# A change to a kernel

A Trainium2 kernel in raw Bass. Each change is traced through the code before it is run; then its result is given, and at the end why.

## The inputs

From the reference program:

~~~python
D_MODEL = 1024
BATCH = 1
SEQ = 256
DEPTH = 1
CHUNK = 64
CONV_W = D_MODEL // 2
CONV_K = 3
N_HEADS = 8
HEAD_DIM = 64
ATT_W = N_HEADS * HEAD_DIM
IDX_HEADS = 4
IDX_DIM = 64
IDX_TOPK = 256
IDX_SCALE = (IDX_HEADS * IDX_DIM) ** -0.5
SPLIT_SIZES = (CONV_W, CONV_W, CONV_W,
               ATT_W, ATT_W, ATT_W,
               IDX_HEADS * IDX_DIM, IDX_DIM, IDX_HEADS,
               D_MODEL, D_MODEL)
IN_W = sum(SPLIT_SIZES)
N_EXPERTS = 32
TOP_K = 4
D_FF = D_MODEL
SWIGLU_LIMIT = 7.0
SWIGLU_ALPHA = 1.702
EXPERT_BLOCK = 256
EPS = 1e-6
kernel_name = 'hybrid_conv_dsa_moe_adaln_block'
_drawn_inputs = setup_inputs
def setup_inputs(seed: int = 0) -> dict:
    key = jax.random.key(seed)
    ks = jax.random.split(key, 20)
    f32 = jnp.float32
    def dense(k, shape, fan_in):
        return jax.random.normal(k, shape, f32) * fan_in ** -0.5
    def gain(k, shape):
        return 1.0 + 0.1 * jax.random.normal(k, shape, f32)
    def bias(k, shape, s):
        return s * jax.random.normal(k, shape, f32)
    L = DEPTH
    return {
        'x': jax.random.normal(ks[0], (BATCH, SEQ, D_MODEL), f32),
        'c': jax.random.normal(ks[1], (BATCH, D_MODEL), f32),
        'w_ada': dense(ks[2], (L, D_MODEL, 6 * D_MODEL), D_MODEL),
        'b_ada': bias(ks[3], (L, 6 * D_MODEL), 0.02),
        'norm1_g': gain(ks[4], (L, D_MODEL)),
        'w_in': dense(ks[5], (L, D_MODEL, IN_W), D_MODEL),
        'conv_w': dense(ks[6], (L, CONV_K, CONV_W), CONV_K),
        'q_norm_g': gain(ks[7], (L, HEAD_DIM)),
        'k_norm_g': gain(ks[8], (L, HEAD_DIM)),
        'w_conv_out': dense(ks[9], (L, CONV_W, D_MODEL), CONV_W),
        'w_attn_out': dense(ks[10], (L, ATT_W, D_MODEL), ATT_W),
        'w_o': dense(ks[11], (L, D_MODEL, D_MODEL), D_MODEL),
        'norm2_g': gain(ks[12], (L, D_MODEL)),
        'w_router': dense(ks[13], (L, D_MODEL, N_EXPERTS), D_MODEL),
        'b_router': bias(ks[14], (L, N_EXPERTS), 0.01),
        'w_gate_up': dense(ks[15], (L, N_EXPERTS, D_MODEL, 2 * D_FF), D_MODEL),
        'b_gate_up': bias(ks[16], (L, N_EXPERTS, 2 * D_FF), 0.02),
        'w_down': dense(ks[17], (L, N_EXPERTS, D_FF, D_MODEL), D_FF),
        'b_down': bias(ks[18], (L, N_EXPERTS, D_MODEL), 0.02),
    }
def setup_inputs(seed=0):
    import zlib
    import numpy as np
    out = dict(_drawn_inputs(seed))
    spreads = {}
    factors = {'q_norm_g': 3.949, 'k_norm_g': 4.021, 'b_router': 3.2, 'b_gate_up': 8.0, 'b_down': 8.0}
    for name, (base, spread) in spreads.items():
        noise = np.random.default_rng([zlib.crc32(name.encode()), seed]).standard_normal(out[name].shape)
        drawn = base * np.exp(spread * noise) if base else spread * noise
        out[name] = __import__('jax').numpy.asarray(drawn.astype(out[name].dtype))
    for name, factor in factors.items():
        out[name] = (out[name] * factor).astype(out[name].dtype)
    return out
~~~

## The kernel

This version passes the check below. Parts that the changes do not touch are left out, as marked.

~~~python
from contextlib import ExitStack
import concourse.bass as bass
from concourse import mybir
F32 = mybir.dt.float32
BF16 = mybir.dt.bfloat16
I32 = mybir.dt.int32
U32 = mybir.dt.uint32
ALU = mybir.AluOpType
ACT = mybir.ActivationFunctionType
AX_X = mybir.AxisListType.X
P = 128
D = 1024
T = 256
NT = T // P
KC = D // P
# ... lines 16 to 25 left out
SLOTS = 64
# ... lines 27 to 32 left out
BANK = 512
RING = 9
FRONT_RING = 6
SLOT = 4096
XIN, GB, GC, Q, K, V, QI, KI, WI, GA, GBR = 0, 512, 1024, 1536, 2048, 2560, 3072, 3328, 3392, 3396, 4420
# ... lines 38 to 57 stand in the diff
        def sb(name, shape, dt=F32):
            return ctx.enter_context(nc.sbuf_tensor(name, shape, dt))
        def sem(name):
            return ctx.enter_context(nc.semaphore(name))
        ps = ctx.enter_context(nc.psum_tensor("ps", [P, 8, BANK], F32))
        ring = sb("ring", [P, RING, SLOT])
        xs = sb("xs", [P, NT, D])
        modacc = sb("modacc", [P, 2, D])
        featT = sb("featT", [P, 2048])
        work = sb("work", [P, 4096])
# ... lines 68 to 70 left out
        g2_row = sb("g2_row", [P, D])
        prod = sb("prod", [P, BANK])
        iota = sb("iota", [P, T])
        ident = sb("ident", [P, P])
        ones = sb("ones", [P, P])
        before = sb("before", [P, P], BF16)
# ... lines 77 to 80 left out
        wr = sb("wr", [P, KC, EXPERTS])
# ... lines 82 to 86 left out
        ov = ring[:, FRONT_RING:RING, :].rearrange("p s n -> p (s n)")
        xn = ov[:, 0:2048].rearrange("p (i n) -> p i n", i=NT)
        sgA = ov[:, 0:2048].rearrange("p (d t) -> p d t", t=T)
        sgB = ov[:, 2048:4096].rearrange("p (d t) -> p d t", t=T)
        q_tok = ov[:, 4096:5120].rearrange("p (i n) -> p i n", i=NT)
        k_tok = ov[:, 5120:6144].rearrange("p (i n) -> p i n", i=NT)
        v_tok = ov[:, 6144:7168].rearrange("p (i n) -> p i n", i=NT)
        yA = ov[:, 4096:5120].rearrange("p (c t) -> p c t", t=T)
        qT = ov[:, 7168:8192].rearrange("p (c t) -> p c t", t=T)
        kT = ov[:, 8192:9216].rearrange("p (c t) -> p c t", t=T)
        qiT = ov[:, 9216:9728].rearrange("p (c t) -> p c t", t=T)
        kiT = ov[:, 9728:9984]
        gains = ov[:, 9984:10112].rearrange("p (a d) -> p a d", a=2)
        xinS = ov[:, 10112:11136].rearrange("p (c t) -> p c t", t=T)
        conv_u = ov[:, 11136:12168].rearrange("p (c t) -> p c t", t=T + 2)
# ... lines 102 to 105 left out
        h2T = featT[:, :].rearrange("p (i k t) -> p i k t", i=NT, k=KC)
        relu = work[:, 0:1024].rearrange("p (b h t) -> p b h t", b=2, h=2)
        yB = work[:, 0:1024].rearrange("p (c t) -> p c t", t=T)
        score = work[:, 1024:1536].rearrange("p (i s) -> p i s", i=NT)
        am = work[:, 1536:2048].rearrange("p (i s) -> p i s", i=NT)
        sq = work[:, 2048:2560]
        lg = work[:, 2048:3072].rearrange("p (b h s) -> p b h s", b=2, h=2)
        pT = work[:, 3072:4096].rearrange("p (b h s t) -> p b h s t", b=2, h=2, s=2)
# ... lines 114 to 120 stand in the diff
        gT = prod[0:EXPERTS, 0:T]
        xg = featT[:, 0:512]
        xg_o = featT[:, 512:1024]
        glu = featT[:, 1024:1536]
        sig = featT[:, 1536:2048]
        lin = work[:, 0:512]
        act_v = work[:, 512:1024]
        actT = work[:, 1024:1536]
        y = work[:, 1536:2048]
# ... lines 130 to 135 left out
        silu_c = vec[:, 0:8]
# ... lines 137 to 141 left out
        rstd = vec[:, 42:44]
# ... lines 143 to 150 left out
        hit = prod[:, 0:256].rearrange("p (i k e) -> p i k e", i=NT, k=ROUTE)
        hit_g = prod[:, 0:256].rearrange("p (i k e) -> p i k e", i=NT, k=ROUTE)
        mask = prod[:, 256:320].rearrange("p (i e) -> p i e", i=NT)
# ... lines 154 to 159 stand in the diff
        gains_in = sem("gains_in")
        down_bias_in = sem("down_bias_in")
        gu_bias_in = sem("gu_bias_in")
        bias_steps = sem("bias_steps")
# ... lines 164 to 167 left out
        rows_out = sem("rows_out")
        sig_c_done = sem("sig_c_done")
        silu_done = sem("silu_done")
# ... lines 171 to 176 stand in the diff
        mod1_ready = sem("mod1_ready")
        hT_dve = sem("hT_dve")
        hT_act = sem("hT_act")
# ... lines 180 to 197 left out
        pv_done = sem("pv_done")
# ... lines 199 to 249 left out
        def slot(item):
            return ring[:, ITEM[item] % FRONT_RING, :]
        def wait_landed(eng, item):
            i = ITEM[item]
            eng.wait_ge(landed[i % FRONT_RING], 16 * (i // FRONT_RING + 1))
# ... lines 255 to 262 left out
        def _(sp):
            sp.dma_start(rows[0:8, :], c.rearrange("b (k p) -> (b k) p", p=P)).then_inc(rows_in, 16)
            sp.dma_start(rows[8:16, :], norm1_g.rearrange("b (k p) -> (b k) p", p=P)).then_inc(rows_in, 16)
            sp.dma_start(rows[16:28, :], conv_w.rearrange("b j (k p) -> (b j k) p", p=P)).then_inc(rows_in, 16)
            sp.dma_start(ada_bias, b_ada.rearrange("b (k n) -> (b k) n", n=BANK)).then_inc(rows_in, 16)
            sp.dma_start(xs[:], x[0].rearrange("(i p) n -> p i n", p=P)).then_inc(x_in, 16)
            for i, (kind, n) in enumerate(STREAM):
# ... lines 270 to 276 stand in the diff
                    src, m = w_ada[0, :, n * BANK:(n + 1) * BANK], BANK
                elif kind == "in":
                    at, m = IN_BLOCK[n]
                    src = w_in[0, :, at:at + m]
                elif kind == "conv_out":
                    src, m = w_conv_out[0], D
                elif kind == "attn_out":
                    src, m = w_attn_out[0], D
                else:
                    src, m = w_o[0, n * 512:(n + 1) * 512, :], D
                k = src.shape[0] // P
                sp.dma_start(ring[:, i % FRONT_RING, 0:k * m].rearrange("p (k m) -> p k m", m=m),
# ... lines 289 to 291 left out
            def load_expert(first, group):
                for q in range(6):
                    n = 6 * first + q
                    s = n % RING
# ... lines 296 to 302 stand in the diff
                        sp.wait_ge(w_used, FRONT_PE + 18 * group + n - RING + 1)
                    e = first + 3 * group
                    if q < 4:
# ... lines 306 to 310 left out
                    sp.dma_start(dst, src).then_inc(landed[s], 16)
                if first == 0:
                    sp.wait_ge(merged, 4)
            turns(sp, load_expert)
            for i in range(NT):
                sp.wait_ge(fin_ready, i + 1)
                sp.dma_start(out[0, i * P:(i + 1) * P, :], xs[:, i, :]).then_inc(out_done, 16)
            sp.wait_ge(out_done, 16 * NT)
        @block.gpsimd
        def _(pool):
            pool.memset(ident[:], 0.0).then_inc(consts, 1)
            pool.memset(ones[:], 1.0).then_inc(consts, 1)
# ... lines 323 to 330 left out
            pool.affine_select(out=before[:], in_=ones_b[:], compare_op=ALU.is_gt, fill=0.0, base=0,
                               pattern=[[1, P]], channel_multiplier=-1).then_inc(consts, 1)
            for r in range(3):
# ... lines 334 to 356 stand in the diff
                pool.tensor_tensor(h2[:, i, :], h2[:, i, :], part[0][:, i, :], ALU.subtract).then_inc(rest0, 1)
                pool.wait_ge(rest0, i + 1)
                pool.wait_ge(part1, i + 1)
                pool.wait_ge(x1_ready, 4)
                pool.tensor_tensor(part[2][:, i, :], h2[:, i, :], part[1][:, i, :], ALU.subtract)\
                    .then_inc(parts_ready, 1)
        @block.scalar
        def _(act):
            n_step = [0]
            def step(ins):
                n_step[0] += 1
                ins.then_inc(act_step, 1)
                act.wait_ge(act_step, n_step[0])
            act.wait_ge(rows_out, 1)
            act.activation(sig_c, small[:, 0:8], ACT.Sigmoid).then_inc(sig_c_done, 1)
            act.wait_ge(x_in, 16)
            for i in range(NT):
                act.activation(featT[:, 0:D], xs[:, i, :], ACT.Square, accum_out=ms[:, i:i + 1]).then_inc(sumsq1, 1)
# ... lines 375 to 380 stand in the diff
                act.activation(hT[:, k, :], ps[:, k // 2, (k % 2) * T:(k % 2 + 1) * T], ACT.Identity, bias=sh1[:, k:k + 1],
                               scale=a1[:, k:k + 1]).then_inc(hT_act, 1)
            act.dma_start(wr[:], w_router[0].rearrange("(k p) e -> p k e", p=P)).then_inc(small_in, 16)
# ... lines 384 to 387 left out
            def job_copy(name, dst, func=ACT.Copy, scale=1.0):
                j = JOB[name]
                act.wait_ge(job_done, j + 1)
                act.activation(dst, ps[:, 4 + j % 2, :], func, scale=scale).then_inc(bank_read[j % 2], 1)
            def fold(ap):
                return ap.rearrange("p c t -> p (c t)")
            job_copy("qi", fold(qiT))
            j = JOB["kiwi"]
            act.wait_ge(job_done, j + 1)
            step(act.activation(kiT, ps[:, 5, 0:T], ACT.Copy))
            act.activation(vec[:, 32:40], ps[:, 5, T:T + 8], ACT.Copy, scale=IDX_SCALE).then_inc(bank_read[1], 1)
# ... lines 399 to 414 left out
            for n, dst in enumerate((qT, qT, kT, kT)):
                act.wait_ge(qk_T, n + 1)
                act.activation(dst[:, :, (n % 2) * P:(n % 2) * P + P], ps[:, n, :].rearrange("p (c t) -> p c t", c=4),
                               ACT.Copy).then_inc(qkT_ready, 1)
# ... lines 419 to 424 left out
            def probs_T_copy(u):
                n = u // 4 + 1
                act.wait_ge(probs_T, u + 1)
                if u >= 2:
                    act.wait_ge(pv_done, u - 1)
                act.activation(pT[:, u % 2, :, 0:n, :],
                               ps[:, 6, :].rearrange("p (h s t) -> p h s t", h=2, s=2)[:, :, 0:n, :],
                               ACT.Copy).then_inc(pT_ready, 1)
            def pv_copy(u):
                i, hp = u // 4, u % 4
# ... lines 435 to 443 stand in the diff
                    job_copy(name, fold(sgA[:, 2 * n:2 * n + 2, :]), ACT.Sigmoid)
                elif name[:-1] == "gB":
                    job_copy(name, fold(sgB[:, 2 * n:2 * n + 2, :]), ACT.Sigmoid)
                elif name in ("mod4", "mod5"):
                    job_copy(name, g1_row[:, (n - 4) * BANK:(n - 3) * BANK])
                elif name in ("mod6", "mod7"):
                    job_copy(name, sh2_row[:, (n - 6) * BANK:(n - 5) * BANK])
                elif name in ("mod10", "mod11"):
                    job_copy(name, g2_row[:, n * BANK:(n + 1) * BANK])
                k = j - FIRST_UNIT_JOB
                if k >= 2 and k % 2 == 0 and k // 2 - 1 < UNITS:
                    pv_copy(k // 2 - 1)
                if k % 2 == 1 and k // 2 < UNITS:
                    probs_T_copy(k // 2)
                if k % 2 == 0 and k // 2 < UNITS:
                    softmax_exp(k // 2)
            act.wait_ge(pv_done, UNITS)
            act.dma_start(bd, b_down[0]).then_inc(down_bias_in, 16)
            def square_sum(i):
                act.wait_ge(x1_ready, 2 * i + 2)
                act.activation(h2[:, i, :], xs[:, i, :], ACT.Square, accum_out=ms[:, i:i + 1]).then_inc(sumsq2, 1)
            def root(i):
                act.wait_ge(ms2_done, i + 1)
                act.activation(rstd[:, i:i + 1], ms[:, i:i + 1], ACT.Sqrt).then_inc(std2_done, 1)
            def h2T_copy(i):
                act.wait_ge(h2_T, i + 1)
                act.wait_ge(job_done, len(JOBS))
                act.activation(h2T[:, i, 4:8, :], ps[:, 2 * i + 1, :].rearrange("p (k t) -> p k t", k=4), ACT.Copy)\
# ... lines 472 to 479 stand in the diff
            square_sum(0)
            root(0)
# ... lines 482 to 491 left out
            def evacuate_gather(sems, dst, v):
                act.wait_ge(sems[2], v)
                act.activation(dst, ps[:, AUX, :], ACT.Copy).then_inc(sems[3], 1)
            def gate_sigmoid(sems, v):
                act.wait_ge(sems[5], v)
                act.activation(sig, glu, ACT.Sigmoid, scale=ALPHA).then_inc(sems[8], 1)
            def evacuate_transposes(sems, dst, v):
                act.wait_ge(sems[10], v)
                act.activation(actT, ps[:, GLU, :], ACT.Copy).then_inc(sems[11], 1)
                act.activation(dst, ps[:, LIN, 0:T], ACT.Copy).then_inc(sems[12], 1)
# ... lines 502 to 522 left out
        def _(dve):
            n_step = [0]
            def step(ins):
# ... lines 526 to 546 stand in the diff
            dve.wait_ge(sig_c_done, 1)
            dve.wait_ge(rows_out, 1)
            dve.tensor_tensor(silu_c, small[:, 0:8], sig_c, ALU.mult).then_inc(silu_done, 1)
            dve.wait_ge(silu_done, 1)
# ... lines 551 to 561 stand in the diff
                                     op1=ALU.mult).then_inc(mod1_ready, 1)
            dve.wait_ge(mod1_ready, 1)
            dve.wait_ge(xT_done, 1)
            for k in range(4):
                dve.tensor_scalar(hT[:, k, :], ps[:, k // 2, (k % 2) * T:(k % 2 + 1) * T], a1[:, k:k + 1], sh1[:, k:k + 1], ALU.mult,
                                  ALU.add).then_inc(hT_dve, 1)
            for i in range(NT):
# ... lines 569 to 571 left out
                step(dve.tensor_scalar(s, relu[:, 0, 0, 0:w], wi[:, i, 0:1], None, ALU.mult))
                for h in range(1, IDX_HEADS):
                    ins = dve.scalar_tensor_tensor(out=s, in0=relu[:, h % 2, h // 2, 0:w], scalar=wi[:, i, h:h + 1],
                                                   in1=s, op0=ALU.mult, op1=ALU.add)
                    if h < IDX_HEADS - 1:
                        step(ins)
                ins.then_inc(score_done, 1)
                dve.wait_ge(score_done, i + 1)
                step(dve.memset(score[0:CHUNK, i, w - CHUNK:w], NEG))
                for r in range(TOPK // 8):
                    step(dve.max(top8, s))
                    step(dve.match_replace(s, top8, s, TAKEN))
                dve.tensor_scalar(am[:, i, 0:w], s, (NEG + TAKEN) / 2, UNSEEN, ALU.is_gt, ALU.mult)\
                   .then_inc(mask_ready, 1)
            for n, (name, src) in enumerate((("q0", q_tok), ("q1", q_tok), ("k0", k_tok), ("k1", k_tok))):
                j = JOB[name]
                dve.wait_ge(bank_read[j % 2], j // 2 + 1)
                step(dve.tensor_tensor(sq, src[:, n % 2, :], src[:, n % 2, :], ALU.mult))
                step(dve.tensor_reduce(hs[:, 8 * n:8 * n + 8], sq.rearrange("p (h d) -> p h d", h=HEADS), AX_X, ALU.add))
            dve.tensor_scalar(hs[:], hs[:], 1.0 / HD, EPS, ALU.mult, ALU.add).then_inc(head_ms, 1)
            dve.wait_ge(head_std, 1)
            step(dve.reciprocal(hs[:], hs[:]))
            dve.wait_ge(gains_in, 32)
            for n, src in enumerate((q_tok, q_tok, k_tok, k_tok)):
                v = src[:, n % 2, :].rearrange("p (h d) -> p h d", h=HEADS)
                step(dve.tensor_tensor(v, v, hs[:, 8 * n:8 * n + 8].unsqueeze(2).broadcast_to([P, HEADS, HD]), ALU.mult))
                dve.tensor_tensor(v, v, gains[:, n // 2, :].unsqueeze(1).broadcast_to([P, HEADS, HD]), ALU.mult)\
                   .then_inc(qk_normed, 1)
            def softmax_max(u):
# ... lines 601 to 604 left out
                dve.scalar_tensor_tensor(out=lg[:, b, :, 0:w], in0=ps[:, 2 * b:2 * b + 2, 0:w], scalar=HD ** -0.5,
                                         in1=am[:, i, 0:w].unsqueeze(1).broadcast_to([P, 2, w]), op0=ALU.mult,
                                         op1=ALU.add).then_inc(logits_read, 1)
# ... lines 608 to 610 left out
            def softmax_scale(u):
                w, b = P * (u // 4 + 1), u % 2
                dve.wait_ge(exp_done, 2 * u + 2)
                step(dve.reciprocal(row_sum[:, b, :], row_sum[:, b, :]))
                dve.tensor_tensor(lg[:, b, :, 0:w], lg[:, b, :, 0:w],
                                  row_sum[:, b, :].unsqueeze(2).broadcast_to([P, 2, w]), ALU.mult)\
                   .then_inc(probs_ready, 1)
            def conv(n):
                j = JOB[f"gc{n}"]
                dve.wait_ge(job_done, j + 1)
                jx = JOB[f"xin{n}"]
                dve.wait_ge(bank_read[jx % 2], jx // 2 + 1)
                dve.tensor_tensor(conv_u[:, 2 * n:2 * n + 2, 2:T + 2],
                                  ps[:, 4 + j % 2, :].rearrange("p (c t) -> p c t", c=2),
                                  xinS[:, 2 * n:2 * n + 2, :], ALU.mult).then_inc(bank_read[j % 2], 1)
# ... lines 626 to 628 left out
                for cc in (2 * n, 2 * n + 1):
                    step(dve.tensor_scalar(yA[:, cc, :], conv_u[:, cc, 0:T], small[:, 16 + cc:17 + cc], None, ALU.mult))
                    for tap in (1, 2):
                        step(dve.scalar_tensor_tensor(out=yA[:, cc, :], in0=conv_u[:, cc, tap:T + tap],
                                                      scalar=small[:, 16 + 4 * tap + cc:17 + 4 * tap + cc],
                                                      in1=yA[:, cc, :], op0=ALU.mult, op1=ALU.add))
            for name in JOBS[FIRST_UNIT_JOB:JOB["pa0"]]:
# ... lines 636 to 665 stand in the diff
                dve.wait_ge(job_done, j + 1)
                dve.wait_ge(bank_read[jg % 2], jg // 2 + 1)
# ... lines 668 to 673 stand in the diff
                s = sgB[:, 2 * n:2 * n + 2, :].rearrange("p c t -> p (c t)")
                m = mT[:, 2 * n:2 * n + 2, :].rearrange("p c t -> p (c t)")
                dve.wait_ge(job_done, j + 1)
                dve.wait_ge(bank_read[jg % 2], jg // 2 + 1)
                dve.tensor_tensor(s, ps[:, 4 + j % 2, :], s, ALU.mult).then_inc(bank_read[j % 2], 1)
                dve.wait_ge(bank_read[j % 2], j // 2 + 1)
                dve.tensor_tensor(m, m, s, ALU.add).then_inc(merged, 1)
            dve.wait_ge(bank_read[1], JOB["mod5"] // 2 + 1)
            def residual(n):
                i, half = n // 2, n % 2
                j = JOB[f"wo{n}"]
                cols = slice(half * BANK, (half + 1) * BANK)
# ... lines 686 to 688 left out
                dve.tensor_tensor(prod[:], ps[:, 4 + j % 2, :], g1_row[:, cols], ALU.mult).then_inc(bank_read[j % 2], 1)
                dve.wait_ge(bank_read[j % 2], j // 2 + 1)
                dve.tensor_tensor(xs[:, i, cols], xs[:, i, cols], prod[:], ALU.add).then_inc(x1_ready, 1)
            def norm2_ms(i):
                dve.wait_ge(sumsq2, i + 1)
                dve.tensor_scalar(ms[:, i:i + 1], ms[:, i:i + 1], 1.0 / D, EPS, ALU.mult, ALU.add).then_inc(ms2_done, 1)
            def norm2_rows(i):
                dve.wait_ge(std2_done, i + 1)
                step(dve.reciprocal(rstd[:, i:i + 1], rstd[:, i:i + 1]))
                step(dve.scalar_tensor_tensor(out=h2[:, i, :], in0=xs[:, i, :], scalar=rstd[:, i:i + 1], in1=a2_row[:],
                                              op0=ALU.mult, op1=ALU.mult))
                dve.tensor_tensor(h2[:, i, :], h2[:, i, :], sh2_row[:], ALU.add).then_inc(h2_ready, 1)
            def h2T_copy(i):
                dve.wait_ge(h2_T, i + 1)
                dve.wait_ge(job_done, len(JOBS))
# ... lines 704 to 706 left out
            def route(i):
                dve.wait_ge(router_done, i + 1)
                step(dve.tensor_copy(lr[:, i, :], ps[:, AUX + i, 0:EXPERTS]))
                step(dve.max(rt[:, 8 * i:8 * i + 8], lr[:, i, :]))
                dve.tensor_scalar(rt[:, 24 + i:25 + i], rt[:, 8 * i:8 * i + 1], -1.0, None, ALU.mult)\
                   .then_inc(top_ready, 1)
                step(dve.max_index(idx8[:, i, :], rt[:, 8 * i:8 * i + 8], lr[:, i, :]))
                step(dve.tensor_copy(idxf[:, i, :], idx8[:, i, 0:ROUTE]))
                step(dve.tensor_tensor(hit[:, i], iota[:, 0:EXPERTS].unsqueeze(1).broadcast_to([P, ROUTE, EXPERTS]),
                                       idxf[:, i, :].unsqueeze(2).broadcast_to([P, ROUTE, EXPERTS]), ALU.is_equal))
                step(dve.tensor_reduce(mask[:, i, :], hit[:, i].rearrange("p k e -> p e k"), AX_X, ALU.add))
# ... lines 718 to 732 left out
            step(dve.scalar_tensor_tensor(out=rank[:], in0=ps[:, GLU, 0:NT * EXPERTS].rearrange("p (i e) -> p i e", i=NT),
                                          scalar=1.0, in1=mask, op0=ALU.add, op1=ALU.mult))
            step(dve.tensor_scalar(rank[:], rank[:], -1.0, None, ALU.add))
            def build_onehot(sems, e, lo):
                for i in range(NT):
                    ins = dve.tensor_scalar(onehot[:, i, :], iota[:, lo], rank[:, i, bass.ds(e, 1)], None, ALU.is_equal)
                ins.then_inc(sems[0], 1)
            def build_scatter(sems, e, lo):
                for i in range(NT):
                    ins = dve.tensor_scalar(sg[:, i], iota[:, lo].unsqueeze(1).broadcast_to([P, 2, SLOTS]),
                                            rank[:, i, bass.ds(e, 1)], gate[:, i, bass.ds(e, 1)], ALU.is_equal, ALU.mult)
# ... lines 744 to 746 left out
            def swiglu(sems, v):
# ... lines 748 to 752 left out
                dve.scalar_tensor_tensor(out=lin, in0=lin, scalar=1.0, in1=glu, op0=ALU.add, op1=ALU.mult)\
# ... lines 754 to 756 left out
                dve.tensor_tensor(act_v, lin, sig, ALU.mult).then_inc(sems[9], 1)
# ... lines 758 to 762 left out
            step(dve.tensor_copy(counts[:], ps[0:1, GLU, NT * EXPERTS:(NT + 1) * EXPERTS]))
# ... lines 764 to 767 left out
            step(dve.reciprocal(rt[:, 26:28], rt[:, 26:28]))
            for i in range(NT):
                step(dve.tensor_scalar(rt[:, 16 + 4 * i:20 + 4 * i], rt[:, 16 + 4 * i:20 + 4 * i], rt[:, 26 + i:27 + i],
                                       None, ALU.mult))
                step(dve.tensor_tensor(hit_g[:, i], hit[:, i],
                                       rt[:, 16 + 4 * i:20 + 4 * i].unsqueeze(2).broadcast_to([P, ROUTE, EXPERTS]),
                                       ALU.mult))
                dve.tensor_reduce(gate[:, i, :], hit_g[:, i].rearrange("p k e -> p e k"), AX_X, ALU.add)\
# ... lines 776 to 779 left out
            def expert(first, group):
# ... lines 781 to 786 left out
                with dve.If(count > SLOTS):
                    with dve.Fori(1, T // SLOTS) as p:
                        with dve.If(count > p * SLOTS):
                            v = dve.snap(more) + 1
                            lo = bass.ds(p * SLOTS, SLOTS)
                            buffers_free()
                            build_onehot(more_sems, e, lo)
                            build_scatter(more_sems, e, lo)
# ... lines 795 to 810 left out
            for i in range(NT):
                for half in range(2):
                    cols = slice(half * BANK, (half + 1) * BANK)
                    step(dve.tensor_tensor(prod[:], ps[:, 2 * i + half, :], g2_row[:, cols], ALU.mult))
                    ins = dve.tensor_tensor(xs[:, i, cols], xs[:, i, cols], prod[:], ALU.add)
                    if half == 0:
                        step(ins)
# ... lines 818 to 820 left out
        def _(pe):
# ... lines 822 to 824 left out
            def feature_job(name, cols, item, src=hT, kc=KC, m=BANK):
                j = JOB[name]
                wait_bank(j)
                wait_landed(pe, item)
                w = slot(item)[:, 0:kc * m].rearrange("p (k m) -> p k m", m=m)
# ... lines 830 to 839 left out
            pe.wait_ge(xn_ready, 2)
            for k in range(KC):
                for i in range(NT):
# ... lines 843 to 855 stand in the diff
            pe.wait_ge(hT_dve, 4)
            pe.wait_ge(hT_act, 4)
            used = [0]
            block_last = {"kiwi": ("in", "idx"), "q1": ("in", "q"), "k1": ("in", "k"), "v1": ("in", "v"),
                          "xin1": ("in", "xin"), "gc1": ("in", "gc"), "gb1": ("in", "gb"), "ga1": ("in", "ga0"),
                          "ga3": ("in", "ga1"), "gB1": ("in", "gB0"), "gB3": ("in", "gB1"), "pa3": ("conv_out", 0),
                          "pb3": ("attn_out", 0)}
            def release(name):
                if name in block_last:
                    assert PE_ITEMS[used[0]] == block_last[name]
                    used[0] += 1
                    pe.wait_ge(job_done, JOB[name] + 1)
                    pe.nop().then_inc(w_used, 1)
            def job(name):
                j = JOB[name]
                bank = ps[:, 4 + j % 2, :]
                n = int(name[-1]) if name[-1].isdigit() else 0
                if name == "qi":
                    finish(feature_job(name, (0, P), item=("in", "idx"), m=GA - QI))
                elif name == "kiwi":
                    wait_bank(j)
                    w = slot(("in", "idx"))[:, 0:KC * (GA - QI)].rearrange("p (k m) -> p k m", m=GA - QI)
                    for half in range(2):
                        for k in range(KC):
                            pe.matmul(bank[64 * half:64 * half + 64, 0:T], w[:, k, KI - QI:KI - QI + 64], hT[:, k, :],
                                      start=(k == 0), stop=(k == KC - 1), skip_group_check=True)
                    for i in range(NT):
                        for k in range(KC):
                            ins = pe.matmul(bank[:, T + 4 * i:T + 4 * i + 4], hT[:, k, i * P:(i + 1) * P],
                                            w[:, k, WI - QI:WI - QI + 4], start=(k == 0), stop=(k == KC - 1),
                                            skip_group_check=True)
                    finish(ins)
                elif name[0] in "qkv":
# ... lines 889 to 891 left out
                    w = slot(item).rearrange("p (k m) -> p k m", m=BANK)
                    for k in range(KC):
                        ins = pe.matmul(bank, hT[:, k, n * P:(n + 1) * P], w[:, k, :], start=(k == 0), stop=(k == KC - 1))
                    finish(ins)
                elif name[:-1] in ("xin", "gc", "gb"):
                    finish(feature_job(name, (2 * n * P, (2 * n + 1) * P), item=("in", name[:-1])))
                elif name[:-1] in ("ga", "gB"):
                    m = n % 2
                    finish(feature_job(name, (2 * m * P, (2 * m + 1) * P), item=("in", f"{name[:-1]}{n // 2}")))
# ... lines 901 to 907 stand in the diff
                                    start=False, stop=True)
                    finish(ins)
                    if b % 2:
                        pe.wait_ge(job_done, j + 1)
                        pe.nop().then_inc(mod_summed, 1)
                elif name[:2] in ("pa", "pb"):
                    if name == "pa0":
                        pe.wait_ge(bank_read[0], JOB["gb0"] // 2 + 1)
                        pe.wait_ge(bank_read[1], JOB["gb1"] // 2 + 1)
                    if name == "pb0":
                        pe.wait_ge(yB_ready, UNITS)
                    finish(feature_job(name, (2 * n * P, (2 * n + 1) * P), src=yA if name[1] == "a" else yB, kc=4,
                                       item=("conv_out", 0) if name[1] == "a" else ("attn_out", 0), m=D))
                else:
                    i, half = n // 2, n % 2
                    wait_bank(j)
                    if n == 0:
                        pe.wait_ge(merged, 4)
                        wait_landed(pe, ("w_o", 0))
                        wait_landed(pe, ("w_o", 1))
                    for k in range(KC):
                        w = slot(("w_o", k // 4)).rearrange("p (k m) -> p k m", m=D)
                        ins = pe.matmul(bank, mT[:, k, i * P:(i + 1) * P], w[:, k % 4, half * BANK:(half + 1) * BANK],
                                        start=(k == 0), stop=(k == KC - 1))
                    finish(ins)
                release(name)
            job("qi")
            job("kiwi")
            pe.wait_ge(bank_read[0], 1)
            pe.wait_ge(bank_read[1], 1)
            for i in range(NT):
                w = P * (i + 1)
                for h in range(IDX_HEADS):
                    half = slice(64 * (h % 2), 64 * (h % 2) + 64)
                    ins = pe.matmul(ps[:, 2 * i + h % 2, (h // 2) * T:(h // 2) * T + w], qiT[half, h // 2, i * P:(i + 1) * P],
                                    kiT[half, 0:w], start=True, stop=True, skip_group_check=True)
                ins.then_inc(dots_done, 1)
            for name in ("q0", "q1", "k0", "k1", "v0", "v1"):
# ... lines 946 to 952 left out
            def logits(u):
# ... lines 954 to 959 left out
                for h in range(2):
                    half = slice(64 * h, 64 * h + 64)
                    ins = pe.matmul(ps[:, 2 * b + h, 0:w], qT[half, hp, i * P:(i + 1) * P], kT[half, hp, 0:w],
# ... lines 963 to 974 left out
            def values(u):
# ... lines 976 to 979 left out
                if u == 0:
                    pe.wait_ge(bank_read[1], JOB["v1"] // 2 + 1)
# ... lines 982 to 987 left out
                ins.then_inc(pv_done, 1)
            for name in JOBS[FIRST_UNIT_JOB:JOB["wo3"]]:
                job(name)
                k = JOB[name] - FIRST_UNIT_JOB
                if k >= 2 and k % 2 == 0 and k // 2 - 1 < UNITS:
                    values(k // 2 - 1)
                if k % 2 == 1 and k // 2 < UNITS:
                    probs_transpose(k // 2)
                if k % 2 == 0 and k // 2 < UNITS:
                    logits(k // 2)
            def turn_h2(i):
                pe.wait_ge(h2_ready, i + 1)
                for k in range(KC):
# ... lines 1001 to 1003 left out
            def router(i):
# ... lines 1005 to 1007 left out
                for k in range(KC):
                    pe.matmul(o, h2T[:, i, k, :], wr[:, k, :], start=(k == 0), stop=False)
                pe.matmul(o, ones[0:1, :], br[:], start=False, stop=True).then_inc(router_done, 1)
            turn_h2(0)
            job("wo3")
            pe.wait_ge(job_done, len(JOBS))
# ... lines 1014 to 1019 left out
            for i in range(NT):
                for half in range(2):
                    pe.matmul(ps[:, 2 * i + half, :], zeros_b[:], ones_b[0:1, 0:1].broadcast_to([1, BANK]), start=True,
# ... lines 1023 to 1034 left out
            def down_biases():
                pe.wait_ge(gT_ready, 1)
                pe.wait_ge(down_bias_in, 16)
                for i in range(NT):
                    for half in range(2):
                        pe.matmul(ps[:, 2 * i + half, :], gT[:, i * P:(i + 1) * P], bd[:, half * BANK:(half + 1) * BANK],
                                  start=False, stop=False, skip_group_check=True)
            def gather(sems, v):
                pe.wait_ge(sems[0], v)
                for k in range(KC):
# ... lines 1045 to 1055 left out
            def gate_up(sems, src, first, group, main):
                for j in range(2):
                    for bank, at in ((GLU, 0), (LIN, FF)):
                        pe.matmul(ps[64 * j:64 * j + 64, bank, :], pick_e[0:96, :],
                                  bias3[:, at + j * BANK:at + (j + 1) * BANK], start=True, stop=False,
                                  skip_group_check=True)
                for k in range(KC):
                    w = wait_sixth(first, group, k // 2) if k % 2 == 0 else w
                    for bank, at in ((GLU, 0), (LIN, FF)):
                        for j in range(2):
                            o = (k % 2) * 2 * FF + at + j * BANK
                            ins = pe.matmul(ps[64 * j:64 * j + 64, bank, :], src[:, k * SLOTS:(k + 1) * SLOTS],
                                            w[:, o:o + BANK], start=False, stop=(k == KC - 1), skip_group_check=True)
                    if main and k % 2 and k < KC - 1:
# ... lines 1070 to 1079 left out
            def down(sems, bank, first, group, main, v):
                pe.wait_ge(sems[11], v)
                for half in range(2):
                    w = wait_sixth(first, group, 4 + half).rearrange("p (k m) -> p k m", m=D)
                    for k in range(4):
                        for j in range(2):
                            ins = pe.matmul(ps[64 * j:64 * j + 64, bank, :],
                                            actT[:, k * P + half * SLOTS:k * P + (half + 1) * SLOTS],
                                            w[:, k, j * BANK:(j + 1) * BANK], start=(half == 0 and k == 0),
                                            stop=(half == 1 and k == 3), skip_group_check=True)
                    if main and half == 0:
# ... lines 1091 to 1097 left out
                        ins = pe.matmul(ps[:, 2 * i + j, :], rows_t[64 * j:64 * j + 64, i * P:(i + 1) * P],
                                        src[64 * j:64 * j + 64, :], start=False, stop=last, skip_group_check=True)
                return ins
# ... lines 1101 to 1107 stand in the diff
                e = pe.snap(first + 3 * group)
                count = pe.value_load(counts[0:1, bass.ds(e, 1)])
                def operands_ready():
# ... lines 1111 to 1143 left out
_INS = ['x', 'c', 'w_ada', 'b_ada', 'norm1_g', 'w_in', 'conv_w', 'q_norm_g', 'k_norm_g', 'w_conv_out', 'w_attn_out',
        'w_o', 'norm2_g', 'w_router', 'b_router', 'w_gate_up', 'b_gate_up', 'w_down', 'b_down']
# ... lines 1146 to 1160 left out
~~~

## The check

Each version is built for the chip and then run in the instruction-level simulator with its race detector on. The run must end, and the outputs must be finite and agree with the reference within bounds. A version can fail by a data race, a semaphore race, a deadlock, NaN or inf, wrong values, a read of memory that it has not written, or a refusal by the build. The simulator fills memory that was never written with NaN and refuses most reads of bytes that still belong to an earlier tile.

## Change 1, to the kernel above

~~~diff
--- before.py
+++ after.py
@@ -38,20 +38,25 @@
 IN_BLOCK = {"xin": (XIN, 512), "gb": (GB, 512), "gc": (GC, 512), "q": (Q, 512), "k": (K, 512), "v": (V, 512),
             "idx": (QI, GA - QI), "ga0": (GA, 512), "ga1": (GA + 512, 512), "gB0": (GBR, 512), "gB1": (GBR + 512, 512)}
 ADA = [("ada", b) for b in range(12)]
-STREAM = (ADA[0:4] + [("in", n) for n in ("idx", "q", "k", "v", "xin")] + ADA[4:6] + [("in", "gc"), ("in", "gb")]
-          + ADA[6:8] + [("in", "ga0"), ("in", "ga1")] + ADA[8:10] + [("in", "gB0"), ("in", "gB1")] + ADA[10:12]
-          + [("conv_out", 0), ("attn_out", 0), ("w_o", 0), ("w_o", 1)])
+STREAM = (ADA[0:4] + [("in", n) for n in ("idx", "q", "k", "v", "xin")]
+          + [ADA[4], ("in", "gc"), ADA[5], ("in", "gb"), ADA[6], ("in", "ga0"), ADA[7], ("in", "ga1"),
+             ADA[8], ("in", "gB0"), ADA[9], ("in", "gB1"), ADA[10], ("conv_out", 0), ADA[11], ("attn_out", 0),
+             ("w_o", 0), ("w_o", 1)])
+EARLY_K = 4
+ADA_HALF = ["xin0", "xin1", "gc0", "gc1", "gb0", "gb1", "ga0", "ga1", "ga2", "ga3", "gB0", "gB1", "gB2", "gB3"]
 ITEM = {item: i for i, item in enumerate(STREAM)}
 PE_ITEMS = [item for item in STREAM if item[0] != "ada"]
 FRONT_PE = len(PE_ITEMS)
 FRONT_USES = [len([i for i in range(len(STREAM)) if i % FRONT_RING == s]) for s in range(FRONT_RING)] \
     + [0] * (RING - FRONT_RING)
-JOBS = (["qi", "kiwi", "q0", "q1", "k0", "k1", "v0", "v1", "xin0", "xin1", "gc0", "gc1", "mod4", "mod5", "gb0", "gb1",
-         "mod6", "mod7", "ga0", "ga1", "ga2", "ga3", "mod8", "mod9", "gB0", "gB1", "gB2", "gB3", "mod10", "mod11"]
-        + [f"pa{n}" for n in range(4)] + [f"pb{n}" for n in range(4)] + [f"wo{n}" for n in range(4)])
+JOBS = (["qi", "kiwi", "q0", "q1", "k0", "k1", "v0", "v1", "xin0", "xin1", "gc0", "gc1", "gb0", "gb1", "mod4", "ga0",
+         "mod5", "ga1", "ga2", "ga3", "mod6", "gB0", "mod7", "gB1", "gB2", "gB3", "mod8", "mod9"]
+        + [f"pa{n}" for n in range(4)] + ["pb0", "mod10", "mod11", "pb1", "pb2", "pb3"] + [f"wo{n}" for n in range(4)])
 JOB = {name: i for i, name in enumerate(JOBS)}
 UNITS = 2 * 4
 FIRST_UNIT_JOB = JOB["xin0"]
+def ada_steps_of(b):
+    return EARLY_K * (b + 1) if b < 4 else EARLY_K * 4 + KC * (b - 3)
 def hybrid_block(nc, x, c, w_ada, b_ada, norm1_g, w_in, conv_w, q_norm_g, k_norm_g, w_conv_out, w_attn_out, w_o,
                  norm2_g, w_router, b_router, w_gate_up, b_gate_up, w_down, b_down, out):
     with ExitStack() as ctx:
@@ -114,7 +119,9 @@
         h2 = work[:, 0:2048].rearrange("p (i n) -> p i n", i=NT)
         bd = work[0:EXPERTS, 2048:3072]
         bias3 = work[0:96, 3072:4096].bitcast(BF16)
-        bias_raw = modacc[0:96, :, :].rearrange("p i n -> p (i n)")
+        bias_raw = ov[0:96, 0:2048]
+        bias_parts = g2_row[0:96, :].bitcast(BF16)
+        ada_rows = work[0:1, 0:2048].rearrange("p (b n) -> p b n", b=4)
         part = [modacc[:, 0, :].bitcast(BF16).rearrange("p (i n) -> p i n", i=NT),
                 modacc[:, 1, :].bitcast(BF16).rearrange("p (i n) -> p i n", i=NT),
                 g1_row[:, :].bitcast(BF16).rearrange("p (i n) -> p i n", i=NT)]
@@ -154,6 +161,9 @@
         landed = [sem(f"landed{s}") for s in range(RING)]
         w_used = sem("w_used")
         ada_steps = sem("ada_steps")
+        ada_row_done = sem("ada_row_done")
+        ada_row_out = sem("ada_row_out")
+        bias_moved = sem("bias_moved")
         x_in = sem("x_in")
         rows_in = sem("rows_in")
         small_in = sem("small_in")
@@ -171,6 +181,7 @@
         sumsq1 = sem("sumsq1")
         ms1_done = sem("ms1_done")
         std1_done = sem("std1_done")
+        rstd1_ready = sem("rstd1_ready")
         xn_ready = sem("xn_ready")
         xT_done = sem("xT_done")
         mod_summed = sem("mod_summed")
@@ -270,7 +281,9 @@
                 if i >= FRONT_RING:
                     was = STREAM[i - FRONT_RING]
                     if was[0] == "ada":
-                        sp.wait_ge(ada_steps, KC * (was[1] + 1))
+                        sp.wait_ge(ada_steps, ada_steps_of(was[1]))
+                        if was[1] < 4:
+                            sp.wait_ge(ada_row_done, was[1] + 1)
                     else:
                         sp.wait_ge(w_used, PE_ITEMS.index(was) + 1)
                 if kind == "ada":
@@ -296,7 +309,7 @@
                     if first == 0:
                         was = STREAM[max(i for i in range(len(STREAM)) if i % FRONT_RING == s)]
                         if was[0] == "ada":
-                            sp.wait_ge(ada_steps, KC * (was[1] + 1))
+                            sp.wait_ge(ada_steps, ada_steps_of(was[1]))
                         else:
                             sp.wait_ge(w_used, PE_ITEMS.index(was) + 1)
                     else:
@@ -334,23 +347,24 @@
                 pool.affine_select(out=pick[:], in_=pick[:], compare_op=ALU.not_equal, fill=1.0, base=-32 * r,
                                    pattern=[[-1, EXPERTS]], channel_multiplier=1).then_inc(consts, 1)
                 pool.wait_ge(consts, 9 + r)
-            pool.wait_ge(mod_summed, 6)
+            pool.wait_ge(xT_done, 1)
             for r in range(3):
                 pool.dma_start(bias_raw[32 * r:32 * r + 32, :], b_gate_up[0]).then_inc(gu_bias_in, 16)
             pool.wait_ge(gu_bias_in, 48)
-            pool.wait_ge(pv_done, UNITS)
             n = 0
             for r in range(3):
                 rs = slice(32 * r, 32 * r + 32)
                 for step in range(r + 1):
                     if step:
-                        pool.tensor_tensor(bias_raw[rs, :], bias_raw[rs, :], bias3[rs, :], ALU.subtract)\
+                        pool.tensor_tensor(bias_raw[rs, :], bias_raw[rs, :], bias_parts[rs, :], ALU.subtract)\
                             .then_inc(bias_steps, 1)
                         n += 1
                         pool.wait_ge(bias_steps, n)
-                    pool.tensor_copy(bias3[rs, :], bias_raw[rs, :]).then_inc(bias_steps, 1)
+                    pool.tensor_copy(bias_parts[rs, :], bias_raw[rs, :]).then_inc(bias_steps, 1)
                     n += 1
                     pool.wait_ge(bias_steps, n)
+            pool.wait_ge(pv_done, UNITS)
+            pool.tensor_copy(bias3, bias_parts).then_inc(bias_moved, 1)
             for i in range(NT):
                 pool.wait_ge(part0, i + 1)
                 pool.wait_ge(h2_T, i + 1)
@@ -375,6 +389,12 @@
                 act.wait_ge(sumsq1, i + 1)
             act.wait_ge(ms1_done, 1)
             act.activation(rstd[:, :], ms[:, :], ACT.Sqrt).then_inc(std1_done, 1)
+            act.wait_ge(rstd1_ready, 1)
+            for i in range(NT):
+                act.activation(xn[:, i, :], xs[:, i, :], ACT.Copy, scale=rstd[:, i:i + 1]).then_inc(xn_ready, 1)
+            for b in range(4):
+                act.wait_ge(ada_row_done, b + 1)
+                act.activation(ada_rows[:, b, :], ps[0:1, 4 + b % 2, :], ACT.Copy).then_inc(ada_row_out, 1)
             act.wait_ge(xT_done, 1)
             act.wait_ge(mod1_ready, 1)
             for k in range(4, KC):
@@ -435,9 +455,13 @@
                 act.wait_ge(pv_done, u + 1)
                 act.activation(yB[:, hp, i * P:(i + 1) * P], ps[:, 7, (u % 2) * P:(u % 2) * P + P], ACT.Copy)\
                    .then_inc(yB_ready, 1)
-            for name in JOBS[FIRST_UNIT_JOB:JOB["pa0"]]:
+            for name in JOBS[FIRST_UNIT_JOB:JOB["wo0"]]:
                 j = JOB[name]
                 n = int(name[-1])
+                if name == "ga0":
+                    act.wait_ge(bias_steps, 9)
+                if name == "mod10":
+                    act.wait_ge(bias_moved, 1)
                 if name[:-1] == "xin":
                     job_copy(name, fold(xinS[:, 2 * n:2 * n + 2, :]))
                 elif name[:-1] == "ga":
@@ -472,8 +496,6 @@
                    .then_inc(h2T_act, 1)
             def split(i):
                 act.wait_ge(h2_ready, i + 1)
-                if i == 0:
-                    act.wait_ge(bias_steps, 9)
                 act.activation(part[0][:, i, :], h2[:, i, :], ACT.Copy).then_inc(part0, 1)
                 act.wait_ge(rest0, i + 1)
                 act.activation(part[1][:, i, :], h2[:, i, :], ACT.Copy).then_inc(part1, 1)
@@ -526,21 +548,21 @@
                 n_step[0] += 1
                 ins.then_inc(dve_step, 1)
                 dve.wait_ge(dve_step, n_step[0])
-            def ada_pair(p):
-                if p >= 2:
-                    dve.wait_ge(mod_summed, p - 1)
-                for b in (2 * p, 2 * p + 1):
+            def ada_block(b, lo, hi):
+                if lo == 0:
+                    if b >= 4 and b % 2 == 0:
+                        dve.wait_ge(mod_summed, b // 2 - 1)
                     wait_landed(dve, ("ada", b))
-                    acc = modacc[:, p % 2, (b % 2) * BANK:(b % 2 + 1) * BANK]
-                    for k in range(KC):
-                        w = slot(("ada", b))[:, k * BANK:(k + 1) * BANK]
-                        if k == 0:
-                            ins = dve.tensor_scalar(acc, w, silu_c[:, 0:1], None, ALU.mult)
-                        else:
-                            ins = dve.scalar_tensor_tensor(out=acc, in0=w, scalar=silu_c[:, k:k + 1], in1=acc,
-                                                           op0=ALU.mult, op1=ALU.add)
-                        ins.then_inc(ada_steps, 1)
-                        dve.wait_ge(ada_steps, KC * b + k + 1)
+                acc = modacc[:, (b // 2) % 2, (b % 2) * BANK:(b % 2 + 1) * BANK]
+                for k in range(lo, hi):
+                    w = slot(("ada", b))[:, k * BANK:(k + 1) * BANK]
+                    if k == 0:
+                        ins = dve.tensor_scalar(acc, w, silu_c[:, 0:1], None, ALU.mult)
+                    else:
+                        ins = dve.scalar_tensor_tensor(out=acc, in0=w, scalar=silu_c[:, k:k + 1], in1=acc,
+                                                       op0=ALU.mult, op1=ALU.add)
+                    ins.then_inc(ada_steps, 1)
+                    dve.wait_ge(ada_steps, (ada_steps_of(b - 1) if b else 0) + k + 1)
             dve.memset(conv_u[:, :, 0:2], 0.0)
             dve.wait_ge(rows_T, 1)
             dve.tensor_copy(small[:, 0:28], ps[:, 7, 0:28]).then_inc(rows_out, 1)
@@ -551,11 +573,9 @@
             dve.wait_ge(sumsq1, 2)
             dve.tensor_scalar(ms[:, :], ms[:, :], 1.0 / D, EPS, ALU.mult, ALU.add).then_inc(ms1_done, 1)
             dve.wait_ge(std1_done, 1)
-            step(dve.reciprocal(rstd[:, :], rstd[:, :]))
-            for i in range(NT):
-                dve.tensor_scalar(xn[:, i, :], xs[:, i, :], rstd[:, i:i + 1], None, ALU.mult).then_inc(xn_ready, 1)
-            ada_pair(0)
-            ada_pair(1)
+            dve.reciprocal(rstd[:, :], rstd[:, :]).then_inc(rstd1_ready, 1)
+            for b in range(4):
+                ada_block(b, 0, EARLY_K)
             dve.wait_ge(mod_summed, 2)
             step(dve.tensor_copy(sh1, ps[:, 7, 32:40]))
             dve.scalar_tensor_tensor(out=a1, in0=ps[:, 7, 40:48], scalar=1.0, in1=small[:, 8:16], op0=ALU.add,
@@ -636,30 +656,25 @@
                 j = JOB[name]
                 n = int(name[-1])
                 bank = ps[:, 4 + j % 2, :]
-                if name == "gc0":
-                    ada_pair(2)
                 if name[:-1] == "gc":
                     conv(n)
-                if name == "gc1":
-                    ada_pair(3)
                 if name[:-1] == "gb":
                     dve.wait_ge(job_done, j + 1)
                     dve.tensor_tensor(yA[:, 2 * n:2 * n + 2, :], bank.rearrange("p (c t) -> p c t", c=2),
                                       yA[:, 2 * n:2 * n + 2, :], ALU.mult).then_inc(bank_read[j % 2], 1)
-                if name == "gb1":
-                    ada_pair(4)
                 if name in ("mod8", "mod9"):
                     a2 = a2_row[:, (n - 8) * BANK:(n - 7) * BANK]
                     dve.wait_ge(job_done, j + 1)
                     dve.wait_ge(small_in, 48)
                     dve.scalar_tensor_tensor(out=a2, in0=bank, scalar=1.0, in1=a2, op0=ALU.add, op1=ALU.mult)\
                        .then_inc(bank_read[j % 2], 1)
-                if name == "mod9":
-                    ada_pair(5)
                 k = j - FIRST_UNIT_JOB
                 if k % 2 == 0 and k // 2 < UNITS:
                     softmax_max(k // 2)
                     softmax_scale(k // 2)
+                if name in ADA_HALF:
+                    b, half = divmod(ADA_HALF.index(name), 2)
+                    ada_block(4 + b, 4 * half, 4 * half + 4)
             for n in range(4):
                 j = JOB[f"pa{n}"]
                 jg = JOB[f"ga{n}"]
@@ -668,6 +683,7 @@
                 dve.tensor_tensor(mT[:, 2 * n:2 * n + 2, :].rearrange("p c t -> p (c t)"), ps[:, 4 + j % 2, :],
                                   sgA[:, 2 * n:2 * n + 2, :].rearrange("p c t -> p (c t)"), ALU.mult)\
                    .then_inc(bank_read[j % 2], 1)
+                ada_block(11, 2 * n, 2 * n + 2)
             for n in range(4):
                 j = JOB[f"pb{n}"]
                 jg = JOB[f"gB{n}"]
@@ -843,13 +859,24 @@
                     ins = pe.transpose(ps[:, k // 2, (k % 2) * T + i * P:(k % 2) * T + (i + 1) * P],
                                        xn[:, i, k * P:(k + 1) * P], ident[:])
             ins.then_inc(xT_done, 1)
+            pe.wait_ge(silu_done, 1)
+            for b in range(4):
+                wait_landed(pe, ("ada", b))
+                if b >= 2:
+                    pe.wait_ge(ada_row_out, b - 1)
+                for k in range(EARLY_K, KC):
+                    ins = pe.matmul(ps[0:1, 4 + b % 2, :], silu_c[:, k:k + 1], slot(("ada", b))[:, k * BANK:(k + 1) * BANK],
+                                    start=(k == EARLY_K), stop=(k == KC - 1))
+                ins.then_inc(ada_row_done, 1)
             pe.wait_ge(rows_out, 1)
             for p in range(2):
-                pe.wait_ge(ada_steps, 2 * KC * (p + 1))
+                pe.wait_ge(ada_steps, ada_steps_of(2 * p + 1))
+                pe.wait_ge(ada_row_out, 2 * p + 2)
                 for k in range(KC):
                     o = ps[:, 7, 32 + 8 * p + k:33 + 8 * p + k]
                     b = 2 * p + k // 4
                     pe.matmul(o, modacc[:, p, k * P:(k + 1) * P], ones[:, 0:1], start=True, stop=False)
+                    pe.matmul(o, ada_rows[:, b, (k % 4) * P:(k % 4 + 1) * P], ones[0:1, 0:1], start=False, stop=False)
                     ins = pe.matmul(o, ada_bias[:, (k % 4) * P:(k % 4 + 1) * P], ident[32:44, 32 + b:33 + b],
                                     start=False, stop=True)
                 ins.then_inc(mod_summed, 1)
@@ -901,7 +928,7 @@
                 elif name[:3] == "mod":
                     b = int(name[3:])
                     wait_bank(j)
-                    pe.wait_ge(ada_steps, KC * (b + 1))
+                    pe.wait_ge(ada_steps, ada_steps_of(b))
                     pe.matmul(bank, ones[:], modacc[:, (b // 2) % 2, (b % 2) * BANK:(b % 2 + 1) * BANK],
                               start=True, stop=False)
                     ins = pe.matmul(bank, ident[32:44, 32 + b:33 + b].broadcast_to([12, P]), ada_bias,
@@ -1101,7 +1128,7 @@
             pe.wait_ge(parts_ready, 2)
             gather(main_sems, 1)
             pe.wait_ge(routed, 1)
-            pe.wait_ge(bias_steps, 9)
+            pe.wait_ge(bias_moved, 1)
             more = pe.alloc_register("pe_more")
             pe.reg_mov(more, 0)
             def expert(first, group):
~~~

### Trace

1. The diff, in order:
- `STREAM` interleaves the ada blocks with the PE blocks; `EARLY_K = 4`, `ADA_HALF`, `JOBS` reordered, `ada_steps_of`.
- `bias_raw` moves from `modacc` to `ov[0:96, 0:2048]`. New `bias_parts` in `g2_row`, new `ada_rows` in `work[0:1, 0:2048]`.
- Semaphores `ada_row_done`, `ada_row_out`, `bias_moved`, `rstd1_ready`.
- SP refill waits use `ada_steps_of` and, for b<4, `ada_row_done`.
- Pool loads the bias after `xT_done`, splits into `bias_parts`, copies to `bias3` after `pv_done`.
- ACT writes `xn` and copies four PSUM rows (banks 4, 5). Its job loop runs to `wo0` with two new waits; `split` loses its `bias_steps` wait.
- DVE: `ada_block` in pieces, `xn` writes gone.
- PE: row matmuls for chunks 4..7 of ada0..3, an extra matmul into each modulation column of bank 7, and waits changed to `ada_steps_of` and `bias_moved`.

2. Stream. New items: 0-3 ada0-3, 4 idx, 5 q, 6 k, 7 v, 8 xin, 9 ada4, 10 gc, 11 ada5, 12 gb, 13 ada6, 14 ga0, 15 ada7, 16 ga1, 17 ada8, 18 gB0, 19 ada9, 20 gB1, 21 ada10, 22 conv_out, 23 ada11, 24 attn_out, 25-26 w_o. That is 27 as before, so `FRONT_USES` stays 5,5,5,4,4,4. PE order is unchanged, so the `release` assertion holds: the `block_last` jobs come as kiwi, q1, k1, v1, xin1, gc1, gb1, ga1, ga3, gB1, gB3, pa3, pb3.

3. Jobs. 8 xin0, 9 xin1, 10-11 gc, 12-13 gb, 14 mod4, 15 ga0, 16 mod5, 17 ga1, 18 ga2, 19 ga3, 20 mod6, 21 gB0, 22 mod7, 23 gB1, 24-25 gB2-3, 26-27 mod8-9, 28-31 pa, 32 pb0, 33 mod10, 34 mod11, 35-37 pb1-3, 38-41 wo. The total is 42. Each is read once: by DVE for gc, gb, mod8, mod9, pa, pb and wo, otherwise by ACT. The ACT loop to `wo0` has no branch for pa/pb, and for k≥20 `k // 2 - 1` is at least 9, so no unit work repeats.

4. Can the stream and jobs deadlock? ada4 finishes on DVE at xin1 (9), before mod4 (14). ada5 finishes at gc1 (11), mod5 is 16. ada6 at 13, mod6 is 20. ada7 at 17, mod7 is 22. ada8 at 19, mod8 is 26. ada9 at 23, mod9 is 27. ada10 at 25, mod10 is 33. ada11 at pa3 (31), mod11 is 34. Every producer comes earlier.
Refills: ada7 (item 15) needs ada4; ada8 (17) needs ada5; ada10 (21) needs ada7, done at ga1, and is wanted at gB2. In front of it item 20 needs the ga0 block, released at job 17. ada11 (23) needs ada8, and item 22 needs ga3. w_o0 (25) needs ada9. No cycle.

5. `modacc` reuse: b=4 waits `mod_summed` 1, b=6 waits 2, b=8 waits 3 (after mod5, job 16, while DVE is at ga2, job 18), b=10 waits 4 (after mod7, job 22, while DVE is at job 24). PE reaches those jobs without needing the later DVE piece. Closed.

6. Step counts. `ada_steps_of(3)`=16 and (4)=24. The wait for b=4, k=0 is 16+0+1=17; for b=1, k=0 it is 4+1=5. Every increment is followed by its own wait, so the counts match. b=11 is split into twos: lo 0, 2, 4, 6, with the landed wait at lo=0 only, which covers the rest.

7. Row matmuls. `silu_c[:, k:k+1]` as stationary and a 512-wide moving chunk give [1,512], one full bank, legal for PE. PE waits `silu_done` and `landed`. b=2 rewrites bank 4 after `ada_row_out` ≥1, b=3 bank 5 after ≥2. ACT reads row b after `ada_row_done` b+1, so bank 4's reader never meets bank 4's writer. Does job qi write bank 4 too soon? PE has passed `ada_row_out` ≥4 at p=1. Refill of slots 0..3 waits both `ada_steps` and `ada_row_done`. Closed.

8. Arithmetic. `modacc` holds chunks 0..3 per partition, summed by `ones`. `ada_rows[:, b, ...]` adds chunks 4..7 through a K=1 matmul with `ones[0:1, 0:1]`, both on partition 0. Then the bias. start is True, False, False on one column; by the Trainium skill (PSUM) only the start matmul of these three clears the bank's bits, and each column's group closes before the next opens. The value is complete.

9. `ada_rows` bytes overlap `relu`, `score`, `am`. Those are written after `dots_done`, and PE issues the dots after its reads of `ada_rows`, completing in order as the TensorE page states. Its write follows `rows_out`, so even a row staging view there would have been transposed already.

10. `xn` on ACT: it waits `rstd1_ready`, which DVE's reciprocal posts, and `xs` by `x_in`. The affine scale may be a per-partition pointer by the ScalarE page. `xn_ready` reaches 2, as PE wants. DVE's own later steps read no `xn`.

11. `bias_raw` over `xn`/`sgA`: the DMA waits `xT_done`, on the last transpose, after which `xn` is dead. `sgA` is first written at ga0, where ACT waits `bias_steps` 9. Steps in total are 1+3+5=9. Those steps need nothing from ACT's later loop, so no cycle. Experts reach ring slots 6..8 only after `merged` 4.

12. `bias_parts` in `g2_row`: 1024 fp32 give 2048 bf16, the width of `bias3`. mod10 writes `g2_row` after `bias_moved`. That copy needs `pv_done` 8, given by PE at job 24, before mod10. `bias3` overlaps `pT`, whose last reader posts `pv_done` 8. PE's later read waits `bias_moved`. Pool touches SBUF only.

13. The removed wait in `split`: it protected `bias_raw` in `modacc`, now gone. The remaining readers of `modacc` are the mod10 and mod11 matmuls, and ACT itself waited `job_done` 34 and 35 in `job_copy`. Closed.

14. `dve.wait_ge(bank_read[1], JOB["mod5"] // 2 + 1)`: mod5 is now job 16, bank 0, so this wait names the wrong semaphore, value 9. Does DVE read `g1_row` unordered? pb0 has already made it wait `bank_read[0]` ≥17, and mod5's increment is number 9 there. mod4 is number 8. The wait is stale but harmless. `sh2_row` (jobs 20, 22; numbers 11, 12) is covered too.

15. `g2_row` at the end: mod10 is number 17 of `bank_read[1]`, and pb1 waits 18. mod11 is number 18 of `bank_read[0]`, and pb2 waits 19. Both are covered. The bias rows `ada_bias` are read by mod11 before any wo job; `prod`, should they lie there, is written first in `residual`, after job 38.

16. The pa0 guards: gb0 is 12 and gb1 13, on banks 0 and 1, so the literal `bank_read[0]` and `bank_read[1]` still match, value 7 each.

17. Left out are the places of `hT`, `mT` and `rows`, and `wait_bank`. `hT` readers end at gB3 (25), before pa0. Nothing printed conflicts.

18. Weighing: no fault is found. The riskiest access is `g1_row` behind the stale `mod5` wait, closed by pb0's `dve.wait_ge(bank_read[j % 2], j // 2 + 1)`. Next is `bias_raw` under `sgA`, closed by `act.wait_ge(bias_steps, 9)`. The forecast is a pass.

Verdict before the run: it passes the check (chance of passing: 86 in 100).

### Result

The version failed with a data race.

~~~text
PsumBankConflict: PSUM bank conflict (core 0): PE WRITE(ps) and the earlier PE WRITE(ps) both use PSUM bank 7, partitions 0-31, and nothing orders them: the earlier instruction is PE instruction #35 and engine PE is only synchronized with PE instructions through #25. PSUM collision: two Tensor Engine matmuls from different row tiles (stationary operands at SBUF partitions 0 and 32, tiling mode 32x128) write the same PSUM bank quadrant (partitions 0-127 and 0-127) without ordering. The PE array runs different row tiles of one tiling mode concurrently; on trn2 this is NRT error 1004 (PSUM_COLLISION) at 4 or more fp32 columns per matmul and silently wrong sums at 1-2 columns.
Prior Instruction I-1869 :  PE Matmult out=[dt.float32@ps_set+3616:[[4096, 128], [1, 1]]] in=[dt.float32@ones_set:[[128, 1], [1, 1]], dt.float32@work_set:[[4096, 1], [1, 128]]] start_tensor_calc=False stop_tensor_calc=False tile_size=(32, 128) tile_position=(0, 0) 
Current Instruction I-1870 :  PE Matmult out=[dt.float32@ps_set+3616:[[4096, 128], [1, 1]]] in=[dt.float32@ident_set+4128:[[128, 12], [1, 1]], dt.float32@prod_set+16384:[[512, 12], [1, 128]]] start_tensor_calc=False stop_tensor_calc=True tile_size=(32, 128) tile_position=(32, 0) 
~~~

## Trying a fix

The message sets two neighbouring PE writes to bank 7 side by side. I-1869 reads `ones` and `work` with K=1 at partition 0, so its tile is (32, 128) at (0, 0); this is the added matmul on `ada_rows`. I-1870 reads `ident` and `prod` from partition 32 (prod offset 16384 = 32 * 512), tile position (32, 0); this is the `ada_bias` matmul. Both write `o`, at offset 3616 = 7 * 512 + 32, and nothing orders them, since queue order does not separate two row tiles of one mode. Before the change a full 128-row matmul alone neighboured the bias matmul. A repair has to put both small matmuls on one row tile. The bias serves the `mod` jobs too, so the new row moves to partition 32, from its PSUM output onwards. A reordering would still leave the tiles adjacent across `k`.

~~~diff
--- before.py
+++ after.py
@@ -122,5 +122,5 @@
         bias_raw = ov[0:96, 0:2048]
         bias_parts = g2_row[0:96, :].bitcast(BF16)
-        ada_rows = work[0:1, 0:2048].rearrange("p (b n) -> p b n", b=4)
+        ada_rows = work[32:33, 0:2048].rearrange("p (b n) -> p b n", b=4)
         part = [modacc[:, 0, :].bitcast(BF16).rearrange("p (i n) -> p i n", i=NT),
                 modacc[:, 1, :].bitcast(BF16).rearrange("p (i n) -> p i n", i=NT),
@@ -395,5 +395,5 @@
             for b in range(4):
                 act.wait_ge(ada_row_done, b + 1)
-                act.activation(ada_rows[:, b, :], ps[0:1, 4 + b % 2, :], ACT.Copy).then_inc(ada_row_out, 1)
+                act.activation(ada_rows[:, b, :], ps[32:33, 4 + b % 2, :], ACT.Copy).then_inc(ada_row_out, 1)
             act.wait_ge(xT_done, 1)
             act.wait_ge(mod1_ready, 1)
@@ -866,5 +866,5 @@
                     pe.wait_ge(ada_row_out, b - 1)
                 for k in range(EARLY_K, KC):
-                    ins = pe.matmul(ps[0:1, 4 + b % 2, :], silu_c[:, k:k + 1], slot(("ada", b))[:, k * BANK:(k + 1) * BANK],
+                    ins = pe.matmul(ps[32:33, 4 + b % 2, :], silu_c[:, k:k + 1], slot(("ada", b))[:, k * BANK:(k + 1) * BANK],
                                     start=(k == EARLY_K), stop=(k == KC - 1))
                 ins.then_inc(ada_row_done, 1)
@@ -877,5 +877,5 @@
                     b = 2 * p + k // 4
                     pe.matmul(o, modacc[:, p, k * P:(k + 1) * P], ones[:, 0:1], start=True, stop=False)
-                    pe.matmul(o, ada_rows[:, b, (k % 4) * P:(k % 4 + 1) * P], ones[0:1, 0:1], start=False, stop=False)
+                    pe.matmul(o, ada_rows[:, b, (k % 4) * P:(k % 4 + 1) * P], ones[32:33, 0:1], start=False, stop=False)
                     ins = pe.matmul(o, ada_bias[:, (k % 4) * P:(k % 4 + 1) * P], ident[32:44, 32 + b:33 + b],
                                     start=False, stop=True)
~~~

Both small matmuls now run on the row tile at partition 32, and their neighbours are full-height matmuls as before the change. The row stays on partition 32 through PSUM, ACT and SBUF, so no count or byte range along the partition changes. New is a one-partition output in column tile 32, a quadrant start like those the kernel uses elsewhere. The larger risk is a second fault that this early stop hid in the reordered jobs or the bias buffers. Chance of passing: 82 in 100.

The patched version passed the check.

The pass confirms that the race is gone; the patched version was not run on a chip. The patch cures the fault without an added wait and gives up nothing of the change. The need for the move to `ps[32:33, ...]` is not proven. "A reordering would still leave the tiles adjacent" holds only for one fixed order: alternating it with `k` keeps the full matmul between, but adds no wait or drain (not run). "A repair has to put both small matmuls on one row tile" still says too much: the rule asks that the two tiles' writes to the bank quadrant be ordered, which a wait or an explicit drain between them would do too. The stale `mod5` wait could be mended too.

## Why change 1 failed

The deciding rule is in the message, and the Trainium skill's PSUM page also states it: different row tiles may not access one bank at the same time, and software must keep them apart. In the passing kernel no two row tiles of one mode met on these columns.

On a chip the sums could come out wrong: each matmul writes one fp32 column, where message and page both give silently wrong sums rather than error 1004 (not run on a chip).

The trace in hindsight. Step 8 went wrong. It noted that the K=1 matmul has both operands "on partition 0", wrote "Then the bias", and checked only the start flags and the sum. It never took the start partition of the next line's operands, and so treated queue order as enough between accumulating matmuls. The PSUM page cited in that step carries the row-tile warning.

Step 9 leaned on in-order completion of matmuls. That serves its own purpose, because the dots come later, but it does not keep two row tiles from overlapping.

The finding of step 18, "no fault is found", falls with step 8. Steps 4, 5, 11 and 14 hold, and the patched version passed with their orders unchanged.

To carry over. When a change adds a matmul that fills only some of the array's rows beside another such matmul into the same PSUM bank and 32-partition quadrant, compare the start partitions of their SBUF operands. Different row tiles of one tiling mode run concurrently, and issue order alone does not protect the accumulation.
